# A change to a kernel

A Trainium2 kernel in raw Bass. Each change is traced through the code before it is run; then its result is given, and at the end why.

## The inputs

From the reference program:

~~~python
D_MODEL = 1024
BATCH = 1
SEQ = 256
DEPTH = 1
POOL_GROUPS = 4
POOL_WINDOWS = (2, 4, 8, 16)
POOL_GROUP_W = 128
POOL_W = POOL_GROUPS * POOL_GROUP_W
POOL_OUT_GROUP_W = D_MODEL // POOL_GROUPS
ATTN_HEADS = 16
HEAD_DIM = 64
ATTN_W = ATTN_HEADS * HEAD_DIM
Q_BLOCK = 128
N_BRANCH = 2
IN_W = POOL_W + 3 * ATTN_W + ATTN_HEADS + N_BRANCH * D_MODEL
PEER_HEADS = 8
N_KEYS = 128
N_EXPERTS = N_KEYS * N_KEYS
PEER_HALF = 128
PEER_KEY_DIM = 2 * PEER_HALF
PEER_TOPK = 16
TOK_CHUNK = 128
N_MOD = 6
EPS = 1e-6
NEG_INF = -1e30
SB_HEADS = 8
DIL_GROUPS = ((128, 1), (512, 4), (2048, 16))
DIL_HEADS_PER_GROUP = 4
N_DIL_GROUPS = len(DIL_GROUPS)
DIL_HEADS = DIL_HEADS_PER_GROUP * N_DIL_GROUPS
SB_WIDTH = SB_HEADS * HEAD_DIM
DIL_WIDTH = DIL_HEADS * HEAD_DIM
DIL_OUT_WIDTH = DIL_HEADS_PER_GROUP * HEAD_DIM
IN_COLS = 3 * SB_WIDTH + 3 * DIL_WIDTH + 2 * D_MODEL
ROPE_THETA = 10000.0
PEER_NKEYS = 128
PEER_EXPERTS = PEER_NKEYS * PEER_NKEYS
PEER_QDIM = 256
def setup_inputs(seed=0):
    out = dict(first_inputs(seed))
    for name, value in second_inputs(seed + 1).items():
        if name != "x":
            out[name + "_2"] = value
    return out
def setup_inputs(seed=0):
    import zlib
    import numpy as np
    out = dict(_drawn_inputs(seed))
    spreads = {}
    factors = {'norm1_g': 4.337,
     'pool_scale': 5.406,
     'norm2_g': 3.634,
     'b_ada_2': 6.018,
     'g_mix_2': 8.0,
     'g_ffn_2': 6.372,
     'g_final_2': 2.834}
    for name, (base, spread) in spreads.items():
        noise = np.random.default_rng([zlib.crc32(name.encode()), seed]).standard_normal(out[name].shape)
        drawn = base * np.exp(spread * noise) if base else spread * noise
        out[name] = __import__('jax').numpy.asarray(drawn.astype(out[name].dtype))
    for name, factor in factors.items():
        out[name] = (out[name] * factor).astype(out[name].dtype)
    return out
~~~

## The kernel

This version passes the check below. Parts that the changes do not touch are left out, as marked.

~~~python
from contextlib import ExitStack
import concourse.bass as bass
from concourse import mybir
F32 = mybir.dt.float32
U32 = mybir.dt.uint32
F32R = mybir.dt.float32r
ALU = mybir.AluOpType
ACT = mybir.ActivationFunctionType
AX = mybir.AxisListType.X
S = 256
D = 1024
KT = 8
# ... lines 13 to 18 left out
NK = 128
JG = 84
SP = 32
T = S - SP
# ... lines 23 to 25 left out
NQ = T // 4
# ... lines 27 to 34 left out
K_ID, K_ONE, K_IOTA, N_KC = 0, 128, 256, 384
# ... lines 36 to 59 left out
def u_slots():
    out, ks, slots = [], 0, 0
    for j in range(NK):
        at = []
        for k in range(KT):
            if j >= JG:
                ks += 1
            if ks * NQ // (KT * (NK - 1 - JG)) > slots and slots <= NQ:
# ... lines 68 to 71 left out
SLOTS = u_slots()
SLOT0 = [sum(len(a) for a in SLOTS[:j]) for j in range(NK + 1)]
def gated_before(j):
    return max(SLOT0[j + 1] - 1, 0)
# ... lines 76 to 93 left out
def fetch_plan():
# ... lines 95 to 100 left out
    def tiles(n):
        nonlocal k
        for _ in range(n):
# ... lines 104 to 109 left out
    for blk in range(2):
# ... lines 111 to 126 left out
def times_done(blk, j):
    per = [gated_before(i) > 0 for i in range(NK)]
# ... lines 129 to 137 left out
        self.e, self.sem, self.n = e, sem, 0
    def mark(self, ins):
        ins.then_inc(self.sem, 1)
        self.n += 1
        return self.n
    def done(self, n):
        self.e.wait_ge(self.sem, n)
# ... lines 145 to 148 left out
def two_block_kernel(nc, smalls, consts, fg1, fg2, cr1, cr2, x, wm1, wr1, win1, wf, wpool, wout1, wq1, sk1, u1, ur1, v1,
                     wr2, win2, wsb, wdil, wout2, wq2, sk2, u2, ur2, v2, out):
    with ExitStack() as ctx:
        def sb(name, shape, dt=F32):
            return ctx.enter_context(nc.sbuf_tensor(name, shape, dt))
        def sem(name):
            return ctx.enter_context(nc.semaphore(name))
        X = sb("X", [128, 2, D])
        HX = sb("HX", [128, KT, 2 * S], F32R)
        HH, HL = HX[:, :, 0:S], HX[:, :, S:2 * S]
        WH = sb("WH", [128, NW, SLOTW], F32R)
        WL = sb("WL", [128, NW, SLOTW], F32R)
        RING = sb("RING", [128, NSLOT, SLOTW])
        AR = sb("AR", [128, 32768])
        SM = sb("SM", [128, N_SMALL])
        KC = sb("KC", [128, N_KC])
        MC = sb("MC", [128, 96])
        GS = sb("GS", [128, 32])
        ST = sb("ST", [128, 48])
        GIT = sb("GIT", [128, 3, S])
        OH = sb("OH", [128, 2, 2, 4, 128])
        PK = sb("PK", [128, 128 // SP, 2, GK])
        SPX = sb("SPX", [128, 2, GK])
        DOT = sb("DOT", [128, GK])
        GEL = sb("GEL", [128, GK])
        SEL = sb("SEL", [128, SP])
        PB = [ctx.enter_context(nc.psum_tensor(f"PB{i}", [128, 512], F32)) for i in range(8)]
        s_small, s_x, s_kc, s_band = sem("s_small"), sem("s_x"), sem("s_kc"), sem("s_band")
        s_c2, s_wb, s_wd, s_out = sem("s_c2"), sem("s_wb"), sem("s_wd"), sem("s_out")
        s_fg = [sem("s_fg1"), sem("s_fg2")]
        s_slot = [sem(f"s_slot{i}") for i in range(NSLOT)]
        s_hi, s_lo, s_used = sem("s_hi"), sem("s_lo"), sem("s_used")
        s_pn = sem("s_pn")
        s_mdv = sem("s_mdv")
        s_silu, s_cond, s_mpe, s_mev, s_mcol, s_mod = sem("s_silu"), sem("s_cond"), sem("s_mpe"), sem("s_mev"), sem("s_mcol"), sem("s_mod")
        s_first = [sem(f"s_first{i}") for i in range(N_START)]
        s_chunk = [sem("s_chunk0"), sem("s_chunk1"), sem("s_chunk2")]
        s_late = [sem("s_late0"), sem("s_late1")]
        s_cr, s_mr = sem("s_cr"), sem("s_mr")
        s_sq, s_ms, s_rt, s_xn = sem("s_sq"), sem("s_ms"), sem("s_rt"), sem("s_xn")
        s_xa = sem("s_xa")
        s_inv = sem("s_inv")
        s_tr, s_gs, s_hv, s_hh, s_hl = sem("s_tr"), sem("s_gs"), sem("s_hv"), sem("s_hh"), sem("s_hl")
        s_dg, s_bp, s_bc, s_up, s_xu = sem("s_dg"), sem("s_bp"), sem("s_bc"), sem("s_up"), sem("s_xu")
        s_zv, s_za, s_fl, s_fo, s_zp = sem("s_zv"), sem("s_za"), sem("s_fl"), sem("s_fo"), sem("s_zp")
        s_pool, s_ro, s_form, s_hfree = sem("s_pool"), sem("s_ro"), sem("s_form"), sem("s_hfree")
        s_sc, s_nm, s_ex, s_sd = sem("s_sc"), sem("s_nm"), sem("s_ex"), sem("s_sd")
        s_tp, s_pt, s_pv, s_sg, s_y, s_ob = sem("s_tp"), sem("s_pt"), sem("s_pv"), sem("s_sg"), sem("s_y"), sem("s_ob")
        s_ev, s_ea, s_z, s_l1, s_lg, s_z2, s_az, s_be = (
            sem("s_ev"), sem("s_ea"), sem("s_z"), sem("s_l1"), sem("s_lg"), sem("s_z2"), sem("s_az"), sem("s_be"))
        s_raw, s_rot, s_rope, s_ps, s_os = sem("s_raw"), sem("s_rot"), sem("s_rope"), sem("s_ps"), sem("s_os")
        s_vs, s_vd = sem("s_vs"), sem("s_vd")
        s_br, s_bt, s_mt = sem("s_br"), sem("s_bt"), sem("s_mt")
        s_qc = sem("s_qc")
        s_qv, s_qa, s_key, s_top, s_topv, s_cand = sem("s_qv"), sem("s_qa"), sem("s_key"), sem("s_top"), sem("s_topv"), sem("s_cand")
        s_ge, s_gx, s_eq, s_em, s_gi, s_gtr, s_git = (
# ... lines 205 to 211 stand in the diff
            sem("s_spent"), sem("s_gel"), sem("s_yp"), sem("s_yt"), sem("s_xt"))
        s_ah, s_al, s_fp, s_tx, s_tg, s_fin = sem("s_ah"), sem("s_al"), sem("s_fp"), sem("s_tx"), sem("s_tg"), sem("s_fin")
        s_ufree = sem("s_ufree")
        s_part, s_sum = sem("s_part"), sem("s_sum")
        s_v, s_a = sem("s_v"), sem("s_a")
        def ar(off, *dims):
            n = 1
            for d in dims:
                n *= d
            assert off + n <= 32768
            v = AR[:, off:off + n]
            if len(dims) == 1:
                return v
            names = "abcd"[:len(dims)]
            return v.rearrange(f"p ({' '.join(names)}) -> p {' '.join(names)}",
                               **{k: d for k, d in zip(names[1:], dims[1:])})
        ident = KC[:, K_ID:K_ID + 128]
        ones = KC[:, K_ONE:K_ONE + 128]
        iota = KC[:, K_IOTA:K_IOTA + 128]
        XN, XG = ar(25856, 2, D), ar(23808, 2, D)
        HT = ar(27904, KT, S)
        BC, DG, UP = ar(30976, D), ar(32000, 2, 128), ar(32256, 2, 256)
        START = ar(0, N_START, 2, 4, 256)
        DIAG0 = [OH[:, 0, n // 4, n % 4, :] for n in range(2, 8)] + [DG[:, n, :] for n in range(2)]
        DIAG = [OH[:, 1, n // 4, n % 4, :] for n in range(8)]
        GATE2 = ar(1024, 4, 2, 4, 256)
        ROWS1, ROWS2, ROWS3 = ar(26112, 3, 2, D), [ar(5216, 2, D), ar(7456, 2, D)], ar(7680, 2, 2, D)
        MR0, MR4 = ar(19232, N_START, 256), ar(13312, 4, 256)
        COND = OH[:, 0, 0, 0:2, :].rearrange("p a (b n) -> p (a b) n", b=4)
        CR = [OH[:, i, :, :, :].rearrange("p a t n -> p (a t n)") for i in (1, 0)]
        uT, qT, kT, vN = ar(0, 2, 512), ar(1024, KT, S), ar(3072, KT, S), ar(5120, 2, D)
        gaT, gbT, yaT, yT = ar(7168, KT, S), ar(9216, KT, S), ar(11264, KT, S), ar(13312, KT, S)
        poT = ar(15360, 4, S)
        C1 = ar(16384, N_P1)
        band = C1[:, K_BAND:K_BAND + 2048].rearrange("p (a g n) -> p a g n", a=2, g=4)
        triF = C1[:, K_TRIF:K_TRIF + 512].rearrange("p (a n) -> p a n", a=2)
        caus = C1[:, K_CAUS:K_CAUS + 128]
        sel8, form = C1[:, K_SEL:K_SEL + 8], C1[:, K_FORM:K_FORM + 4]
        RH, LF, NF = ar(19232, 8, S), ar(21664, S), ar(21920, S)
        FO = ar(21280, 2, 128)
        FO5 = FO.rearrange("p a (x y c) -> p a x y c", x=2, y=2)
        fl = ar(21536, 4, 32)
        fx, fa, fe = fl[:, 0, :], fl[:, 1, :], fl[:, 2, :]
        sS, pT = ar(22176, 6, 384), ar(24480, 4, 384)
        SX = ar(26016, 4, 6, 2)
        qsT, ksT, vsN = ar(0, 4, S), ar(1024, 4, S), ar(2048, 2, 512)
        qdT, kdT, vdN = ar(3072, 6, S), ar(4608, 6, S), ar(6144, 2, 768)
        gsT, gdT, mT = ar(7680, KT, S), ar(9728, KT, S), ar(11776, KT, S)
        oS, oD = ar(13824, 4, S), ar(14848, 2, S)
        C2 = ar(15360, N_P2)
        sm01, sneg = C2[:, K_SM01:K_SM01 + 128], C2[:, K_SNEG:K_SNEG + 128]
        triI = C2[:, K_TRII:K_TRII + 128]
        perm = C2[:, K_PERM:K_PERM + 128]
# ... lines 265 to 273 left out
        PG = ar(4096, NK, T)
# ... lines 275 to 345 left out
        def sync_program(e):
# ... lines 347 to 356 left out
            for f, (kind, i) in enumerate(PLAN):
# ... lines 358 to 372 left out
                if (kind, i) == ("w", W_V + 6):
                    e.wait_ge(s_gp, NQ)
# ... lines 375 to 395 left out
        def tensor_program(e):
# ... lines 397 to 433 left out
            def mod_chunk(g):
                w = chunk(g)
                ps, o, _ = chunk_sums(g)
# ... lines 437 to 444 left out
                for u in range(2):
                    for k in range(4):
                        r = e.matmul(ps[32 * k:32 * k + 32, o:o + 256], COND[:, 4 * u + k, :], w[:, u, k, :],
# ... lines 448 to 661 left out
                    e.wait_ge(s_up, 1)
                rows_out(c, u)
            for g in range(20, 24):
                mod_chunk(g)
            transposed(1)
            for g in range(20, 24):
                columns(g)
            def whole(b, n):
                wh, wl = (t.rearrange("p (k n) -> p k n", k=KT) for t in (hi(n), lo(n)))
                tile_ready(e, n)
                for k in range(KT):
                    if k:
                        e.matmul(PB[b][:, 0:256], wl[:, k, :], HH[:, k, :], start=False, stop=False)
                    r = e.matmul(PB[b][:, :], wh[:, k, :], HX[:, k, :], start=k == 0, stop=k == KT - 1)
                    if k == 0:
                        e.matmul(PB[b][:, 0:256], wl[:, k, :], HH[:, k, :], start=False, stop=False)
                r.then_inc(s_used, 1)
            def peer(blk, n_q, n_u, n_v, h0):
                def scores(a):
                    for hh in range(2):
                        i = 4 * blk + 2 * a + hh
                        landed(e, ("s", i))
                        w = raw(("s", i)).rearrange("p (h n) -> p h n", h=8)
                        for hq in range(2):
                            b = 4 + 2 * hh + hq
                            if a:
                                e.wait_ge(s_top, 8 * blk + 2 * hh + hq + 1)
                            else:
                                e.wait_ge(s_qv, 12 * blk + (8 * hh + 4 * hq if hh + hq else 2))
                            for t in range(4):
                                r = e.matmul(PB[b][:, 128 * t:128 * t + 128],
                                             qP[:, 8 * hh + 4 * hq + t, 128 * a:128 * a + 128], w[:, 4 * hq + t, :],
                                             start=True, stop=True)
                        r.then_inc(s_key, 1)
                for c in range(8):
                    if c < 3:
                        half(1 + c, 0, n_q + 2 * c, h0 if c == 0 else None)
                        half(1 + c, 1, n_q + 2 * c + 1)
                        if c == 0:
                            for k in range(KT):
                                r = e.transpose(PB[4 + k // 4][0:SP, 128 * (k % 4):128 * (k % 4) + 128], HT[:, k, T:S],
                                                ident)
                                if k % 4 == 3:
                                    r.then_inc(s_hr, 1)
                        continue
                    for t in (2 * c, 2 * c + 1):
                        if t == 7:
                            e.wait_ge(s_qa, blk + 1)
                        else:
                            e.wait_ge(s_qv, 12 * blk + (1 if t == 6 else t - 6))
                        whole(1 + t % 3, n_q + t)
                e.wait_ge(s_hc, 2 * blk + 2)
                scores(0)
# ... lines 715 to 721 stand in the diff
                        r = e.matmul(PB[b][:, 128 * t:128 * t + 128], OH[:, i, 0, t, :], OH[:, i, 1, t, :],
                                     start=True, stop=True)
                    r.then_inc(s_gp, 1)
                for j in range(NK):
                    n = n_u + j
                    b = 1 + (8 + j) % 3
                    if j == 38:
                        scores(1)
                    if j >= 3:
                        e.wait_ge(s_act, NK * blk + j - 2)
                        if gated_before(j - 3):
                            e.wait_ge(s_tm, times_done(blk, j - 3))
                    tile_ready(e, n)
                    wh, wl = (t.rearrange("p (k n) -> p k n", k=KT) for t in (hi(n), lo(n)))
                    q = SLOT0[j]
                    k0 = 0
                    for k in range(KT):
                        due = k in SLOTS[j]
                        if due or k == KT - 1 or (j, k) in ((JG - 1, 3), (NK - 1, 3)):
                            if WIDE[j]:
                                for m in range(KT):
                                    if m == 0:
                                        e.matmul(both_parts(b), wh[:, m, :], dense(m), start=True, stop=False)
                                    r = e.matmul(PB[b][:, 0:T], wl[:, m, :], HH[:, m, 0:T], start=False, stop=False)
                                    if m:
                                        r = e.matmul(both_parts(b), wh[:, m, :], dense(m), start=False, stop=m == KT - 1)
                                k0 = KT
                            for m in range(k0, k + 1):
                                r = three(PB[b][:, 0:T], wh[:, m, :], wl[:, m, :], HH[:, m, 0:T], HL[:, m, 0:T],
                                          m == 0, m == KT - 1)
                            k0 = k + 1
                        if k == KT - 1:
                            r.then_inc(s_used, 1)
                        if (j, k) == (NK - 1, 3):
                            r.then_inc(s_ufree, 1)
                        if (j, k) == (JG - 1, 3):
                            e.wait_ge(s_top, 8 * blk + 8)
                            e.wait_ge(s_gi, 2 * blk + 2)
                            for s in range(3):
                                for a in range(2):
                                    r = e.transpose(PB[4 + s][:, 128 * a:128 * a + 128], GI[:, s, a, :], ident)
                                r.then_inc(s_gtr, 1)
                        if due:
                            if q < NQ:
                                if q < 4 and q > 0:
                                    e.wait_ge(s_git, 3 * blk + q)
                                gates(q)
                            q += 1
                def weighted(c, n, start, stop):
                    k, cs = n % 4, slice(128 * c, 128 * c + 128)
# ... lines 772 to 777 stand in the diff
                    for c in (0, 4, 5, 6, 7, 1, 2, 3):
                        if n == 0 and c == 1:
                            e.wait_ge(s_act, NK * (blk + 1))
                            e.wait_ge(s_tm, times_done(blk, NK - 1))
                        r = weighted(c, n, n == 0, False)
                    r.then_inc(s_used, 1)
                def gathered(c):
                    return e.matmul(PB[c][:, 2 * T:2 * T + SP], ACC[:, 128 * c:128 * c + 128], SEL[:, :], start=True,
                                    stop=True)
                def back(h):
                    for a in range(2):
                        for q in range(4):
                            e.wait_ge(s_yt, 8 * blk + 4 * h + q + 1)
                            r = e.transpose(PB[2 * h + a][:, 128 * q:128 * q + 128],
                                            YT[:, 4 * h + q, 128 * a:128 * a + 128], ident)
                        r.then_inc(s_xt, 1)
                e.wait_ge(s_al, NK * blk + NK - 1)
                tile_ready(e, n_v + NK - 2)
                for c in range(2):
                    for n in range(NK - NW, NK - 1):
                        weighted(c, n, False, False)
                e.wait_ge(s_al, NK * blk + NK)
                tile_ready(e, n_v + NK - 1)
                for c in range(KT):
                    for n in range(NK - 1 if c < 2 else NK - NW, NK):
                        r = weighted(c, n, False, n == NK - 1)
                    if c == KT - 1:
                        r.then_inc(s_used, NW)
                    if c == 0:
                        e.wait_ge(s_sel, 1)
                        e.wait_ge(s_spent, N_GATHER * (blk + 1))
                    gathered(c).then_inc(s_fp, 1)
                    if c == KT - 2:
                        back(0)
                back(1)
            peer(0, W_WQ, W_U, W_V, 12)
            transposed(2)
            for c in range(2):
                half(1 + c, 0, W2_Q + 2 * c, 16 if c == 0 else None)
                half(1 + c, 1, W2_Q + 2 * c + 1)
                if c == 0:
                    bcast(1, (6, 7))
            for c in range(2):
                half((3, 4)[c], 0, W2_K + 2 * c)
                half((3, 4)[c], 1, W2_K + 2 * c + 1)
            def pos(h):
                return 4 * (h % 2) + h // 2
            def z0(h):
                return PB[pos(h) // 2][:, 256 * (pos(h) % 2):256 * (pos(h) % 2) + 256]
            def z1(h):
                return PB[4 + pos(h) // 4][:, 128 * (pos(h) % 4):128 * (pos(h) % 4) + 128]
            def qk(h):
                p0, k = 64 * (h % 2), h // 2
# ... lines 831 to 1001 left out
        def scalar_program(e):
            own = Own(e, s_a)
            filled = 0
            def fill(k, n=NW):
                nonlocal filled
                while filled < min(k + n, N_TILES):
# ... lines 1008 to 1011 left out
                    e.activation(hi(t), raw(("w", t), words(t)), ACT.Copy).then_inc(s_hi, 1)
                    filled += 1
            def copy(dst, src, done):
                e.activation(dst, src, ACT.Copy).then_inc(done, 1)
# ... lines 1016 to 1024 left out
            def norm_part(i, kp, mo, sh, gs):
# ... lines 1026 to 1028 left out
                n = own.mark(e.activation(HT[:, k, :], PB[4 + k % 4][:, 256 * (k // 4):256 * (k // 4) + 256], ACT.Identity,
                                          bias=MC[:, mo + sh + k:mo + sh + k + 1], scale=GS[:, gs + k:gs + k + 1]))
                own.done(n)
                e.wait_ge(s_hv, 4 * i + kp + 1)
                e.activation(HH[:, 2 * kp:2 * kp + 2, :], HT[:, 2 * kp:2 * kp + 2, :], ACT.Copy).then_inc(s_hh, 1)
            def norm_mod(i, mo, sh, gs):
                own_h = [0] * 4
                def turned(kp):
                    k = 2 * kp + 1
                    own_h[kp] = own.mark(e.activation(
                        HT[:, k, :], PB[4 + k % 4][:, 256 * (k // 4):256 * (k // 4) + 256], ACT.Identity,
                        bias=MC[:, mo + sh + k:mo + sh + k + 1], scale=GS[:, gs + k:gs + k + 1]))
                def high(kp):
                    own.done(own_h[kp])
                    e.wait_ge(s_hv, 4 * i + kp + 1)
                    e.activation(HH[:, 2 * kp:2 * kp + 2, :], HT[:, 2 * kp:2 * kp + 2, :], ACT.Copy).then_inc(s_hh, 1)
# ... lines 1045 to 1054 left out
            def scaled(dst, src, i, col):
                e.wait_ge(s_inv, i + 1)
                e.activation(dst[:, 1, :], src[:, 1, :], ACT.Copy, scale=ST[:, col:col + 1]).then_inc(s_xa, 1)
            def chunk_out(g):
                ps, o, rows = chunk_sums(g)
# ... lines 1060 to 1062 left out
                copy(rows, ps[:, o:o + 256], s_mev)
# ... lines 1064 to 1077 left out
            e.activation(ST[:, 47:48], SM[:, 0:1], ACT.Sqrt, scale=0.0)
# ... lines 1079 to 1104 left out
            e.activation(uT[:, :, 256:512], pair(2), ACT.Copy).then_inc(s_za, 2)
            e.wait_ge(s_zv, 3)
            n = own.mark(e.activation(fa, fx, ACT.Abs))
            own.done(n)
            n = own.mark(e.activation(fe, fa, ACT.Exp, scale=-1.0))
            own.done(n)
            e.activation(fa, fe, ACT.Ln, bias=1.0).then_inc(s_fl, 1)
# ... lines 1112 to 1116 left out
            for h in range(2):
                e.wait_ge(s_pool, h + 1)
                e.activation(poT[:, 2 * h:2 * h + 2, :], pair(3 + h), ACT.Copy).then_inc(s_ro, 1)
# ... lines 1120 to 1132 left out
            def y_high(p):
# ... lines 1134 to 1138 left out
                e.activation(HH[:, p, :], yT[:, p, :], ACT.Copy).then_inc(s_hh, 1)
            for i in range(10):
                n = W_VV + 2 * i
                fill(n)
                if i < 8:
                    for m in range(2):
# ... lines 1145 to 1147 left out
                        for a, (s0, w) in enumerate(((0, 128), (128, 256))):
                            r = e.activation(sS[:, si, s0:s0 + w], sS[:, si, s0:s0 + w], ACT.Exp,
                                             bias=SX[:, 2, si, a:a + 1], accum_out=SX[:, 1, si, a:a + 1])
# ... lines 1151 to 1177 left out
            fill(W_GATE + 15)
            gates_out(15)
            y_high(4)
            y_high(5)
            fill(W_OUT)
            y_high(6)
            y_high(7)
            chunk_in(22)
            chunk_in(23)
            def out_proj(n0, x0):
                for c in range(4):
                    fill(n0 + 2 * c)
                    fill(n0 + 2 * c + 1)
                    if c == 0:
                        sqrt_table()
                    for a in range(2):
                        e.wait_ge(s_xu, x0 + 2 * c + a + 1)
                        square(X[:, a, 256 * c:256 * c + 256], a, c, 256).then_inc(s_sq, 1)
            sqrt_table()
            for i, (c, u) in enumerate(OUT_ORDER):
                fill(W_OUT + i + 1, NW if i < 7 else 2)
                if u:
                    for a in range(2):
                        e.wait_ge(s_xu, 2 * c + a + 1)
                        square(X[:, a, 256 * c:256 * c + 256], a, c, 256).then_inc(s_sq, 1)
            root(1)
            scaled(XN, X, 1, 31)
            for g in range(20, 24):
                chunk_out(g)
            norm_mod(1, 0, 24, 8)
            fill(W_WQ)
            fill(W_WQ + 1)
            def peer(blk, n_q, n_u, n_v, gelu, gate):
                for c in range(8):
                    if c < 3:
                        fill(n_q + 2 * c)
                        fill(n_q + 2 * c + 1)
                    if c == 0:
                        for h in range(2):
                            e.wait_ge(s_hr, 2 * blk + h + 1)
                            copy(HROW[0:SP, 512 * h:512 * h + 512], PB[4 + h][0:SP, :], s_hc)
                    if c == 1:
                        e.wait_ge(s_used, n_q + 2 * c + 2)
                        copy(qP[:, 2 * c:2 * c + 2, :], pair(1 + c % 3), s_qa)
                    if c >= 3:
                        for t in (2 * c, 2 * c + 1):
                            fill(n_q + t)
                            e.wait_ge(s_used, n_q + t + 1)
                            copy(qP[:, t, :], PB[1 + t % 3][:, 256:512], s_qc)
                step = 0
                q_next = 0
                def one_hots():
                    nonlocal q_next
# ... lines 1231 to 1244 stand in the diff
                    e.activation(HH[:, n % 4, 0:T], PG[:, V_ORDER[n], :], ACT.Copy).then_inc(s_ah, 1)
                for j in range(NK):
                    if j and WIDE[j - 1]:
                        e.wait_ge(s_used, n_u + j)
                        copy(PG[:, j - 1, :], PB[1 + (7 + j) % 3][:, T:2 * T], s_part)
                    fill(n_u + j)
                    if j and WIDE[j - 1]:
                        e.wait_ge(s_sum, added(blk, j - 1))
                        e.activation(PG[:, j - 1, :], PG[:, j - 1, :], gelu).then_inc(s_act, 1)
                    for _ in range(choose_steps(j)):
                        step += 1
                        if step in CHOSEN:
                            a = CHOSEN[step]
                            g = GI[:, 0, a, :].rearrange("p (h k) -> p h k", h=8)
                            e.wait_ge(s_ge, 2 * blk + a + 1)
# ... lines 1260 to 1268 stand in the diff
                    b = 1 + (8 + j) % 3
                    if j == NK - 1:
                        e.wait_ge(s_ufree, blk + 1)
                        e.wait_ge(s_gm, NQ * (blk + 1))
                        stage(0)
                        stage(1)
                    e.wait_ge(s_used, n_u + j + 1)
                    if j >= 80:
                        e.wait_ge(s_git, 3 * blk + 3)
                        e.wait_ge(s_pk, blk + 1)
                    if G:
                        r = e.activation(PB[b][:, 256:256 + G], PB[b][:, 0:G], gelu)
                        if G < T:
                            r = e.activation(PG[:, j, G:T], PB[b][:, G:T], gelu)
                        r.then_inc(s_act, 1)
                    else:
                        e.activation(PG[:, j, :], PB[b][:, 0:T], gelu).then_inc(s_act, 1)
                e.wait_ge(s_used, n_v)
                e.wait_ge(s_gm, NQ * (blk + 1))
                e.wait_ge(s_tm, times_done(blk, NK - 1))
                own.done(own.n)
                e.wait_ge(s_act, NK * blk + NK)
                for n in range(NK - NW):
                    stage(n + 2)
                    fill(n_v + n)
                    if blk == 0 and n == V_FIRST - 2:
                        e.wait_ge(s_al, 23)
                        rows_in(24)
                    if blk == 0 and n == V_FIRST + 9:
                        e.wait_ge(s_al, 33)
                        rows_in(25)
                    if blk == 0 and n - 4 in IN_V and IN_V[n - 4] < 24 + N_IN_V - 2:
                        e.wait_ge(s_mdv, IN_V[n - 4] - 23)
                        rows_in(IN_V[n - 4] + 2)
                    if blk == 0 and n == 12:
                        e.wait_ge(s_cr, 32)
                        e.activation(CR[1], CR[1], ACT.Silu).then_inc(s_silu, 1)
                    if n == GELU_AT:
                        e.wait_ge(s_spent, N_GATHER * blk + GK)
                        e.activation(GEL[:, :], DOT[:, :], gelu).then_inc(s_gel, 1)
                    if n == SQRT_AT:
                        sqrt_table()
                stage(NK - 1)
                fill(n_v + NK - NW)
                for c in range(KT):
                    e.wait_ge(s_fp, 8 * blk + c + 1)
                    e.wait_ge(s_mod, 9 if blk else 7)
                    e.activation(YT[:, c, :], PB[c][:, T:T + S], ACT.Copy, scale=gate[:, c:c + 1]).then_inc(s_yp, 1)
                for h in range(2):
                    for a in range(2):
                        i = 4 * blk + 2 * h + a
                        cs = slice(512 * h, 512 * h + 512)
# ... lines 1321 to 1346 left out
            def decayed(i):
                tmp = tiles_of(i, tA, zq)
                own.done(own.mark(e.activation(tmp, bank_z(i), ACT.Abs)))
                return own.mark(e.activation(tmp, tmp, ACT.Exp, scale=-1.0))
            for c in range(3):
# ... lines 1352 to 1355 left out
                e.activation(qdT[:, 2 * c:2 * c + 2, :], pair(6 + c % 2), ACT.Copy, scale=0.125).then_inc(s_raw, 1)
# ... lines 1357 to 1363 left out
            for i in range(6):
                tmp = tiles_of(i, tA, zq)
                e.activation(tmp, tmp, ACT.Ln, bias=1.0).then_inc(s_l1, 1)
# ... lines 1367 to 1374 left out
            for c in range(3):
# ... lines 1376 to 1380 left out
                for i in range(max(3 * c - 3, 0), 3 * c):
# ... lines 1382 to 1384 left out
                    if i < 4:
                        n = own.mark(e.activation(dst[:, :, 128:256], bank_z(i)[:, :, 128:256], ACT.Copy))
# ... lines 1387 to 1398 left out
            for i in range(8):
                s, u = i // 2, 2 * i + 1
                fill(W2_GATE + 2 * i)
                if i % 2 == 0:
                    for m in range(2):
                        si, L = 2 * (s % 2) + m, 384 * (1 + half_rows(s))
                        e.wait_ge(s_nm, 16 + 2 * s + m + 1)
                        e.activation(sD[:, si, 0:L], sD[:, si, 0:L], ACT.Exp, bias=ST[:, 16 + 2 * si:17 + 2 * si],
# ... lines 1407 to 1418 left out
            for k in range(KT):
                e.wait_ge(s_mt, k + 1)
                e.activation(HH[:, k:k + 1, :], mT[:, k:k + 1, :], ACT.Copy).then_inc(s_hh, 1)
# ... lines 1422 to 1428 left out
        def vector_program(e):
# ... lines 1430 to 1458 left out
            def row_sums(n):
                for _ in range(n):
# ... lines 1461 to 1466 left out
            def mean_squares(i, sq, n, a0=0, a1=2, o=8, r=24, scale=None, inv=0):
# ... lines 1468 to 1475 left out
                if scale is not None:
                    own.done(own.mark(e.tensor_tensor(s1, src, scale, ALU.mult)))
                    own.done(own.mark(e.tensor_tensor(s1, s1, scale, ALU.mult)))
# ... lines 1479 to 1549 left out
            e.tensor_tensor(fx.rearrange("p (a n) -> p a n", a=2), PB[5][:, 0:32].rearrange("p (a n) -> p a n", a=2),
                            SM[:, C_BF:C_BF + 16].unsqueeze(1).to_broadcast([128, 2, 16]), ALU.add).then_inc(s_zv, 1)
            for c in range(4):
# ... lines 1553 to 1570 left out
                if c == 1:
# ... lines 1572 to 1575 left out
                    e.tensor_tensor(RH, NF.unsqueeze(1).to_broadcast([128, 8, 256]),
                                    sel8.unsqueeze(2).to_broadcast([128, 8, 256]), ALU.mult).then_inc(s_form, 1)
# ... lines 1578 to 1689 left out
            def choose(blk):
                for a in range(2):
# ... lines 1692 to 1717 left out
                    e.wait_ge(s_pair, blk + 1)
                    own.done(own.mark(e.scalar_tensor_tensor(out=TA, in0=ff[:, :, 0, :], scalar=64.0,
                                                             in1=pair0.unsqueeze(1).to_broadcast([128, 8, 16]),
# ... lines 1721 to 1743 left out
                    e.tensor_tensor(g, ts, ts[:, :, 0:1].to_broadcast([128, 8, 16]), ALU.subtract).then_inc(s_ge, 1)
# ... lines 1745 to 1751 left out
                    e.tensor_tensor(g, g, rc.unsqueeze(2).to_broadcast([128, 8, 16]), ALU.mult)
                    yield
                    own.done(t_ab)
                    for s in range(2):
                        for m in range(2):
                            hk = slice(64 * m, 64 * m + 64)
                            row = iota[:, 0:16] if s else pair0
                            e.tensor_tensor(EQ[:, hk, :], ABF[:, a, s, hk].unsqueeze(2).to_broadcast([128, 64, 16]),
                                            row.unsqueeze(1).to_broadcast([128, 64, 16]),
                                            ALU.is_equal if s else ALU.is_ge).then_inc(s_eq, 1)
                            yield
                        yield
                        dst = GI[:, 2, a, :] if s else ABF[:, a, 1, :]
                        for m in range(2):
                            hk = slice(64 * m, 64 * m + 64)
                            e.wait_ge(s_em, 8 * blk + 4 * a + 2 * s + m + 1)
                            r = e.tensor_reduce(dst[:, hk], EQ[:, hk, :], AX, ALU.add)
                            if m == 0:
                                yield
                                yield
                        if s:
                            r.then_inc(s_gi, 1)
                            yield
                            continue
                        own.done(own.mark(r))
                        bits = ABF[:, a, 1, :].bitcast(U32)
                        yield
                        e.tensor_scalar(AB[:, a, 0, :], bits, 6, 127, ALU.logical_shift_right, ALU.bitwise_and)
                        own.done(own.mark(e.tensor_scalar(AB[:, a, 1, :], bits, 63, None, ALU.bitwise_and)))
                        own.done(own.mark(e.tensor_copy(GI[:, 1:3, a, :], AB[:, a, :, :])))
                        own.done(own.mark(e.tensor_tensor(ABF[:, a, 1, :], ABF[:, a, 0, :], GI[:, 2, a, :], ALU.subtract)))
                        yield
            def chosen(blk):
                for s in range(3):
                    e.wait_ge(s_gtr, 3 * blk + s + 1)
                    e.tensor_copy(GIT[:, s, :], PB[4 + s][:, 0:256]).then_inc(s_git, 1)
            def chunk_step(n):
                n0, t = n - (n - V_FIRST) % 4, (n - V_FIRST) % 4
                if n0 in IN_V and t % 2:
                    row_sum(IN_V[n0], t // 2)
            def peer(blk, n_q, n_u, n_v, gate):
                for c in range(8):
                    if c < 3:
                        fill(n_q + 2 * c)
                        fill(n_q + 2 * c + 1)
                    if c in (0, 2):
                        e.wait_ge(s_used, n_q + 2 * c + 2)
                        copy(qP[:, 2 * c:2 * c + 2, :], pair(1 + c % 3), s_qv)
                    if c >= 3:
                        for t in (2 * c, 2 * c + 1):
                            fill(n_q + t)
                            e.wait_ge(s_qc, 10 * blk + t - 5)
                            e.tensor_tensor(qP[:, t, :], PB[1 + t % 3][:, 0:256], qP[:, t, :], ALU.add).then_inc(s_qv, 1)
                steps = choose(blk)
                def one_hots(q):
# ... lines 1807 to 1829 stand in the diff
                    if n >= 4:
                        e.wait_ge(s_used, n_v + n - 3)
                    e.wait_ge(s_ah, NK * blk + n + 1)
                    e.tensor_tensor(HL[:, n % 4, 0:T], PG[:, V_ORDER[n], :], HH[:, n % 4, 0:T].bitcast(F32),
                                    ALU.subtract).then_inc(s_al, 1)
                def gathered(m):
                    M = N_GATHER * blk + m
                    buf, k = GB[:, M % N_BUF, :], m % GK
                    e.wait_ge(s_gb[M % N_BUF], 16 * (M // N_BUF + 1))
                    if m == 0:
                        e.wait_ge(s_hd, 16 * (128 // SP - 1) * (blk + 1))
                    if m < GK:
                        r = e.tensor_tensor_reduce(buf, buf, HROW, 1.0, 0.0, ALU.mult, ALU.add, DOT[:, k:k + 1])
                        r.then_inc(s_spent, 1)
                        return
                    if k == 0:
                        e.wait_ge(s_gel, blk + 1)
                        own.done(own.mark(e.tensor_tensor(GEL[:, :], GEL[:, :], SPX[:, 1, :], ALU.mult)))
                        e.tensor_scalar(ACC, buf, GEL[:, 0:1], None, ALU.mult).then_inc(s_spent, 1)
                        return
                    e.wait_ge(s_spent, M)
                    r = e.scalar_tensor_tensor(out=ACC, in0=buf, scalar=GEL[:, k:k + 1], in1=ACC, op0=ALU.mult, op1=ALU.add)
                    r.then_inc(s_spent, 1)
                for j in range(NK):
                    if j and WIDE[j - 1]:
                        e.wait_ge(s_part, added(blk, j - 1))
                        e.tensor_tensor(PG[:, j - 1, :], PB[1 + (7 + j) % 3][:, 0:T], PG[:, j - 1, :],
                                        ALU.add).then_inc(s_sum, 1)
                    if j >= JG - 1:
                        fill(n_u + j)
                    if blk == 0 and j == 16:
                        e.wait_ge(s_mcol, nth(24))
                        add_bias(0, C_B1, 40, 48)
                    for _ in range(choose_steps(j)):
                        next(steps, None)
                    fill(n_u + j)
                    if j == JG - 1:
                        for _ in steps:
                            pass
                        ts = slice(128 - SP, 128)
                        own.done(own.n)
                        i1, i2, gt = (GI[ts, s, 1, :].rearrange("p (g k) -> p g k", k=GK) for s in (1, 2, 0))
                        e.wait_ge(s_gi, 2 * blk + 2)
                        e.tensor_copy(PK[ts, :, 1, :], gt)
                        e.scalar_tensor_tensor(out=PK[ts, :, 0, :].bitcast(U32), in0=i1, scalar=128.0, in1=i2, op0=ALU.mult,
                                               op1=ALU.add).then_inc(s_pk, 1)
                        chosen(blk)
                        e.wait_ge(s_git, 3 * blk + 3)
                        one_hots(0)
                    for n in range(len(SLOTS[j])):
                        q = SLOT0[j] + n
                        if q + 1 < NQ:
                            one_hots(q + 1)
# ... lines 1883 to 1886 left out
                    if not SLOTS[j]:
# ... lines 1888 to 1893 left out
                e.wait_ge(s_gm, NQ * (blk + 1))
# ... lines 1895 to 1968 left out
            def rope(dst, c, b, n):
# ... lines 1970 to 1975 left out
                e.tensor_tensor(r0, pair(b), sin.unsqueeze(1).to_broadcast([128, 2, 256]), ALU.mult)
                m = own.mark(e.tensor_tensor(r1, d, cos.unsqueeze(1).to_broadcast([128, 2, 256]), ALU.mult))
                own.done(m)
                e.tensor_tensor(d, r0, r1, ALU.add).then_inc(s_rope, 1)
            def log_rest(i):
# ... lines 1981 to 1985 left out
                r = e.scalar_tensor_tensor(out=dd, in0=dd, scalar=-1.0,
                                           in1=sm01.unsqueeze(1).to_broadcast([128, 2 if i < 4 else 4, 128]),
# ... lines 1988 to 2012 left out
            for c in range(3):
# ... lines 2014 to 2018 left out
                for i in range(max(3 * c - 3, 0), 3 * c):
                    dst = tiles_of(i, A0, A1)
                    e.wait_ge(s_z2, 1)
                    e.tensor_tensor(dst[:, :, 0:128], bank_z(i)[:, :, 0:128],
                                    sneg.unsqueeze(1).to_broadcast([128, 2 if i < 4 else 4, 128]),
# ... lines 2024 to 2097 left out
        def gpsimd_program(e):
            def peer(blk, ur, v):
# ... lines 2100 to 2102 left out
                for a in range(2):
                    vv = V16[:, a, :, :].rearrange("p (h s) k -> p h s k", s=2)
                    ff = IF[:, a, :, :].rearrange("p (h s) k -> p h s k", s=2)
                    if a == 0:
# ... lines 2107 to 2112 left out
                        r.then_inc(s_pair, 1)
# ... lines 2114 to 2116 left out
                    for i in range(8):
                        w = PAIRS[i]
                        e.tensor_tensor(CA[:, :, PAIR0[i]:PAIR0[i] + w], vv[:, :, 0, i:i + 1].to_broadcast([128, 8, w]),
                                        vv[:, :, 1, 0:w], ALU.add)
                    e.tensor_tensor(CA[:, :, PAIR0[8]:N_PAIR], vv[:, :, 0, 8:16],
                                    vv[:, :, 1, 0:1].to_broadcast([128, 8, 8]), ALU.add).then_inc(s_cand, 1)
                    for s in range(2):
                        eq = EQ[:, :, :].rearrange("p (h k) j -> p h k j", h=8)
                        for h in range(8):
# ... lines 2126 to 2128 left out
                            r = e.tensor_tensor(eq[:, h], eq[:, h], f.unsqueeze(1).to_broadcast([128, 16, 16]), ALU.mult)
# ... lines 2130 to 2253 left out
~~~

## The check

Each version is built for the chip and then run in the instruction-level simulator with its race detector on. The run must end, and the outputs must be finite and agree with the reference within bounds. A version can fail by a data race, a semaphore race, a deadlock, NaN or inf, wrong values, a read of memory that it has not written, or a refusal by the build. The simulator fills memory that was never written with NaN and refuses most reads of bytes that still belong to an earlier tile. The race detector takes semaphore waits and drains, with what follows from them, as order. Queue order serves between TensorE's matmuls and transposes, except in the row-tile case below; on another engine it does not order a compute instruction's write after an earlier compute instruction's read, whatever the distance. It also counts as data races, when nothing orders them, two engines on one PSUM bank and 32-partition quadrant, reads included; two matmuls from different row tiles of one tiling mode into one bank and quadrant; and two Pool instructions in which different Q7 cores both read or both write the same 16 partitions, the cores being counted from each operand's start partition. A wait on an engine's compute instruction covers its earlier compute instructions. Most reads of SBUF or PSUM bytes last written under another tensor's name are refused, padding included.

## Change 1, to the kernel above

~~~diff
--- before.py
+++ after.py
@@ -205,7 +205,7 @@
             sem("s_ge"), sem("s_gx"), sem("s_eq"), sem("s_em"), sem("s_gi"), sem("s_gtr"), sem("s_git"))
         s_ov, s_oa, s_gp, s_gm, s_act, s_tm = (
             sem("s_ov"), sem("s_oa"), sem("s_gp"), sem("s_gm"), sem("s_act"), sem("s_tm"))
-        s_pair = sem("s_pair")
+        s_pair, s_gc = sem("s_pair"), sem("s_gc")
         s_hr, s_hc, s_hd, s_pk, s_sx, s_sel = sem("s_hr"), sem("s_hc"), sem("s_hd"), sem("s_pk"), sem("s_sx"), sem("s_sel")
         s_gb = [sem(f"s_gb{i}") for i in range(N_BUF)]
         s_spent, s_gel, s_yp, s_yt, s_xt = (
@@ -715,7 +715,7 @@
                 def gates(q):
                     b, i = 4 + (3 + q) % 4, q % 2
                     if q >= 4:
-                        e.wait_ge(s_gm, NQ * blk + q - 3)
+                        e.wait_ge(s_gc, NQ * blk + q - 3)
                     e.wait_ge(s_ov, NQ * blk + q + 1)
                     e.wait_ge(s_oa, NQ * blk + q + 1)
                     for t in range(4):
@@ -772,6 +772,7 @@
                     e.matmul(both_parts(c), hi(n_v + n)[:, cs], dense(k), start=start, stop=False)
                     return e.matmul(PB[c][:, 0:T], lo(n_v + n)[:, cs], HH[:, k, 0:T], start=False, stop=stop)
                 e.wait_ge(s_gm, NQ * (blk + 1))
+                e.wait_ge(s_gc, NQ * (blk + 1))
                 for n in range(NK - NW):
                     e.wait_ge(s_al, NK * blk + n + 1)
                     tile_ready(e, n_v + n)
@@ -1231,14 +1232,16 @@
                     q = q_next
                     q_next += 1
                     i = q % 2
-                    e.wait_ge(s_git, 3 * blk + 2)
-                    if q >= 2:
-                        e.wait_ge(s_gp, NQ * blk + q - 1)
+                    e.wait_ge(s_ov, NQ * blk + q + 1)
                     for t in range(4):
-                        n = own.mark(e.activation(OH[:, i, 0, t, :], iota, ACT.Abs, scale=-1.0,
-                                                  bias=GIT[:, 1, 4 * q + t:4 * q + t + 1]))
-                    own.done(n)
-                    e.activation(OH[:, i, 0, :, :], OH[:, i, 0, :, :], ACT.Relu, scale=-1.0, bias=1.0).then_inc(s_oa, 1)
+                        r = e.activation(OH[:, i, 1, t, :], OH[:, i, 1, t, :], ACT.Copy,
+                                         scale=GIT[:, 0, 4 * q + t:4 * q + t + 1])
+                    r.then_inc(s_oa, 1)
+                def gates_kept(q, n):
+                    e.wait_ge(s_gm, NQ * blk + q + 1)
+                    e.activation(PG[:, n:NK, 4 * q:4 * q + 4],
+                                 PB[4 + (3 + q) % 4][:, :].rearrange("p (r n) -> p n r", r=4)[:, n:NK, :],
+                                 ACT.Copy).then_inc(s_gc, 1)
                 def stage(n):
                     if n >= 4:
                         e.wait_ge(s_used, n_v + n - 3)
@@ -1260,9 +1263,12 @@
                             e.activation(g, g, ACT.Exp).then_inc(s_gx, 1)
                     if j == JG - 1:
                         one_hots()
-                    for _ in SLOTS[j]:
+                    for n in range(len(SLOTS[j])):
+                        q = SLOT0[j] + n
                         if q_next < NQ:
                             one_hots()
+                        if q:
+                            gates_kept(q - 1, j)
                     if WIDE[j]:
                         continue
                     G = 4 * gated_before(j)
@@ -1807,23 +1813,20 @@
                     i = q % 2
                     if q >= 2:
                         e.wait_ge(s_gp, NQ * blk + q - 1)
-                    for t in range(4):
-                        c = 4 * q + t
-                        r = e.tensor_scalar(OH[:, i, 1, t, :], iota, GIT[:, 2, c:c + 1], GIT[:, 0, c:c + 1],
-                                            ALU.is_equal, ALU.mult)
-                    r.then_inc(s_ov, 1)
+                    e.tensor_tensor(OH[:, i, :, :, :], iota.unsqueeze(1).unsqueeze(1).to_broadcast([128, 2, 4, 128]),
+                                    GIT[:, 1:3, 4 * q:4 * q + 4].unsqueeze(3).to_broadcast([128, 2, 4, 128]),
+                                    ALU.is_equal).then_inc(s_ov, 1)
                 def gated(q, n):
                     ps = PB[4 + (3 + q) % 4][:, :].rearrange("p (r n) -> p n r", r=4)
                     pg = PG[:, :, 4 * q:4 * q + 4]
                     e.wait_ge(s_gp, NQ * blk + q + 1)
                     e.wait_ge(s_act, NK * blk + n)
-                    e.tensor_tensor(pg[:, 0:n, :], ps[:, 0:n, :], pg[:, 0:n, :], ALU.mult)
-                    e.tensor_copy(pg[:, n:NK, :], ps[:, n:NK, :]).then_inc(s_gm, 1)
+                    e.tensor_tensor(pg[:, 0:n, :], ps[:, 0:n, :], pg[:, 0:n, :], ALU.mult).then_inc(s_gm, 1)
                 def times(j):
                     G = 4 * gated_before(j)
                     if j >= 0 and G:
                         e.wait_ge(s_act, NK * blk + j + 1)
-                        e.wait_ge(s_gm, NQ * blk + gated_before(j))
+                        e.wait_ge(s_gc, NQ * blk + gated_before(j))
                         e.tensor_tensor(PG[:, j, 0:G], PB[1 + (8 + j) % 3][:, 256:256 + G], PG[:, j, 0:G],
                                         ALU.mult).then_inc(s_tm, 1)
                 def stage(n):
~~~

### Trace

1. The diff, in order.
 - New semaphore `s_gc`.
 - PE `gates(q)`: for q >= 4 waits `s_gc` instead of `s_gm` before reusing bank `4 + (3 + q) % 4`.
 - PE value phase: adds a wait `s_gc >= NQ * (blk + 1)`.
 - ACT `one_hots`: waits `s_ov`, then scales `OH[:, i, 1, t, :]` in place by `GIT[:, 0, ...]`; the Abs/Relu and the `s_git`/`s_gp` waits go.
 - ACT `gates_kept(q, n)`: after `s_gm`, copies PSUM rows n..127 into `PG[:, n:NK, 4q:4q+4]`, increments `s_gc`.
 - ACT slot loop: adds `gates_kept(q - 1, j)`.
 - DVE `one_hots`: one `is_equal` over both halves of `OH[:, i]`.
 - DVE `gated`: only the multiply remains. `times` waits `s_gc`.

2. Operands and values. The DVE output is [128,2,4,128]. `iota` has steps 0, 0, 1; `GIT[:, 1:3, 4q:4q+4]` repeats its last dim. That is three free dims, all F32, all in SBUF from partition 0, so a three-pattern `tensor_tensor` fits. Half 0 compares with GIT row 1 and half 1 with row 2, as before. Row 1 comes from `AB[:, a, 0, :]`, bits shifted and masked with 127, hence integers; relu(1 - |x|) on integers equals `is_equal`. Gate times 0 or 1 is the same whether applied in the compare or later by ACT. ACT.Copy with a [P,1] scale already occurs in `scaled`. Values are kept.

3. OH handshake. q=0: DVE writes OH[0], `s_ov`=1; ACT waits 1, scales, `s_oa`=1; PE waits both. q=2: DVE waits `s_gp >= 1`, so gates(0) has read OH[0], and PE had waited on ACT's pass over it. Is DVE's overwrite ordered after ACT's in-place read? Yes, through `s_oa`, PE, `s_gp`. The removed `s_git` wait: `s_ov` follows `chosen(blk)` on DVE, which wrote all three GIT rows and waited for them. The removed `s_gp` wait is inherited through DVE's.

4. OH half 0 now has DVE as writer. COND (OH[:, 0, 0, 0:2]) and the DIAG views are read by TensorE earlier. DVE reaches `one_hots(0)` after `chosen` waited for `s_gtr`, and that PE transpose stands after those matmuls. In block 0 the load of CR[1] over OH[0] is issued in left-out lines; the printed `e.wait_ge(s_gp, NQ)` at W_V + 6 fits it, and the Silu waits for `s_cr`. CR spans both halves, and DVE already wrote half 1 here, so the same order serves half 0.

5. Slot numbers. T=224, NQ=56, and slots come when ks*56//344 rises: q=0 at ks=7 (j=84, k=6), q=55 at ks=344 (j=126, k=7), q=56 at ks=351 (j=127, k=6). ACT runs `gates_kept(0..55)`: 56 increments per block, matching `NQ * (blk + 1)`. `gated_before(j)` = SLOT0[j+1]-1 is exactly the number kept by the end of j's slots.

6. Does the split row agree? DVE's call of `gated` is in left-out lines 1883 to 1886. Slot q must gate q-1 for `gated_before` to be the count, and row j's columns below G are activated into PSUM and multiplied by `times(j)`, so row j itself must be kept raw: n = j. The copy starts at j as well. Row 126: G=220, the last four columns are activated, then multiplied by gated(55, 127). Row 127: G=224, all through `times`.

7. Banks. gates(0) uses bank 7, gates(1..3) banks 4..6, gates(4) bank 7. DVE reads first, then ACT after `s_gm`, then PE after `s_gc`. gates(4) waits `s_gc >= 1`, which is kept(0), which itself waited `s_gm` 1. So DVE and ACT never meet on a bank. In the value phase `weighted` overwrites banks 4 to 7; the added wait for 56 covers kept(55) from bank 6.

8. Races on PG. ACT's new write to rows 84 and up lands in AR bytes formerly scratch and HT. Could an old reader still be running? ACT waits for `s_gm` from `gated`, placed where DVE's own copy used to be written, and a wait on a DVE instruction covers its earlier ones and what they waited for. ACT's own earlier HT reads went through `s_hh`, PE and `s_used`. Then `times(j)` reads and writes PG[j, 0:G] after `s_gc >= gated_before(j)`. ACT's activation writes columns G and up of row j, disjoint from columns kept up to then; later keeps start at rows above j. `gated` reads rows below n only, behind `s_act`.

9. Later readers. ACT waits `times_done` before its main stage loop, and final values of kept cells come from `times`. stage(0) and stage(1) precede that wait; V_ORDER is left out, but their `s_gm` wait is unchanged and every kept cell is rewritten by `times`, which already was an outstanding write there. Nothing new is exposed.

10. Deadlock at the start? ACT at j=83 waits for `s_ov` 1. DVE needs `chosen`, which needs PE's transposes at (83, 3); PE there needs `s_act` 81. The old code blocked ACT at the same point on `s_git`, which comes from the same `chosen`. ACT's choice steps and fill stand before it, so DVE can drain `steps`.

11. Deadlock in the middle? PE slot q waits for kept(q-4), done by ACT in slot q-3. Three slots are at least 18 k-steps, so slot q-3 lies in j-2 or j-3. DVE's gated there needs `s_act` for row j-3 at most, and PE at j has already passed that wait. ACT's one_hots(q-2) in that slot needs DVE's one_hots(q-2), which needs gates(q-4): already issued. `times(j)` also waits `s_act` for row j, and ACT issues that activation after j's keeps, so the `s_gc` wait adds no cycle wherever it is called.

12. Deadlock at the end? kept(55, 127) needs gated(55), which needs gates(55) at (126, 7) and row 126 activated; ACT has done it before j=127. No one-hot is left to build. PE then reaches its new wait with ACT free to finish. Closed.

13. Weighing. No fault found. The riskiest access is ACT's PSUM read and PG write in `gates_kept`; `e.wait_ge(s_gm, NQ * blk + q + 1)` closes it before and the `s_gc` waits in `gates`, `times` and the value phase after. Residual doubt is in DVE's left-out calls. The forecast is a pass.

Verdict before the run: it passes the check (chance of passing: 89 in 100).

### Result

The version passed the check. It also gave the right result on a Trainium2 chip.

## Why change 1 passed

A near version failed with a data race:

~~~text
PsumBankConflict: PSUM bank conflict (core 0): Activation READ(PB7) and the earlier DVE READ(PB7) both use PSUM bank 7, partitions 0-31, and nothing orders them: the earlier instruction is DVE instruction #853 and engine Activation is only synchronized with DVE instructions through #852.
Prior Instruction I-23343 : DVE TensorTensor wait:S[s_act]>=85 out=[dt.float32@AR_set+4096:[[32768, 128], [224, 85], [1, 4]]] in=[dt.float32@PB7_set:[[512, 128], [1, 85], [128, 4]], dt.float32@AR_set+4096:[[32768, 128], [224, 85], [1, 4]]] op=AluOpType.mult  update:S[s_gm]++1
[cut]
~~~

From that version to this one:

~~~diff
--- before.py
+++ after.py
@@ -716,5 +716,4 @@
                     b, i = 4 + (3 + q) % 4, q % 2
                     if q >= 4:
-                        e.wait_ge(s_gm, NQ * blk + q - 3)
                         e.wait_ge(s_gc, NQ * blk + q - 3)
                     e.wait_ge(s_ov, NQ * blk + q + 1)
@@ -1240,5 +1239,5 @@
                     r.then_inc(s_oa, 1)
                 def gates_kept(q, n):
-                    e.wait_ge(s_gp, NQ * blk + q + 1)
+                    e.wait_ge(s_gm, NQ * blk + q + 1)
                     e.activation(PG[:, n:NK, 4 * q:4 * q + 4],
                                  PB[4 + (3 + q) % 4][:, :].rearrange("p (r n) -> p n r", r=4)[:, n:NK, :],
~~~

Both ACT and DVE now read each gate bank. DVE's `gated` multiplies rows below n from `PB[4 + (3 + q) % 4]`, and ACT's `gates_kept` copies rows n to 127 from the same bank. Two reads on one bank and quadrant still conflict: the check counts this as a race, and the Trainium skill's PSUM page says a ScalarE read with a VectorE read raises a collision.

The line that keeps it right is `e.wait_ge(s_gm, NQ * blk + q + 1)` in `gates_kept`: ACT starts only after DVE's multiply has incremented `s_gm`.

The near version waited there on `s_gp`, the matmul's semaphore, which releases DVE and ACT together. Its message names DVE #853, the multiply on PB7 with 85 rows, `wait:S[s_act]>=85` and offset 4096, which is `gated(0, 85)`. Activation was synchronized only through #852.

The same wait makes the chain transitive. `s_gc` follows `s_gm`, so `gates` may drop its own `s_gm` wait: before gates(4) refills bank 7, `s_gc >= 1` covers ACT's copy and DVE's multiply. The near version held both waits on PE, but these order PE only, not ACT against DVE. The near version on a chip: not run.

The trace in hindsight. The forecast was right. Step 7 decided it: DVE reads, ACT follows `s_gm`, PE follows `s_gc`, on banks 7, 4, 5, 6 and 7 again.

Step 8 is false in "ACT's new write to rows 84 and up": slot 0 falls at (84, 6) but `if q:` skips it. Slot 1 comes at ks=13, (85, 4), so the first call is `gates_kept(0, 85)` and the rows start at 85, as the near message's 85 rows also show.

Steps 4, 6 and 9 leaned on left-out lines: the CR[1] load, the calls of `gated`, V_ORDER. The near message bears out n = 85 for q = 0, and the pass settles the simulator's view of the rest. The correct chip result is a separate run.

To carry over. When part of a PSUM evacuation moves to a second engine that reads the same bank and quadrant, check that the later reader's wait is on the first reader's completion and not only on the matmul that releases both, and that the refill waits for the last reader.
